# A change to a kernel

A Trainium2 kernel in raw Bass. Each change is traced through the code before it is run; then its result is given, and at the end why.

## The inputs

From the reference program:

~~~python
D_MODEL = 1024
BATCH = 1
SEQ = 512
DEPTH = 2
CONF_WIDTH = 512
CONF_KERNEL = 31
SC_WIDTH = 512
SC_KERNEL = 3
MLA_HEADS = 8
QK_NOPE = 64
QK_ROPE = 32
V_HEAD = 64
Q_LORA = 384
KV_LORA = 256
MLA_WIDTH = MLA_HEADS * V_HEAD
ROPE_THETA = 10000.0
Q_BLOCK = 128
N_BRANCH = 3
LN_EPS = 1e-5
RMS_EPS = 1e-6
DEEPNORM_ALPHA = (2 * DEPTH) ** 0.25
DEEPNORM_BETA = (8 * DEPTH) ** -0.25
ADA_SCALE = 0.5
IN_SIZES = (2 * CONF_WIDTH, CONF_WIDTH, 3 * SC_WIDTH, SC_WIDTH, Q_LORA, KV_LORA, QK_ROPE, MLA_WIDTH, N_BRANCH * D_MODEL)
D_IN = 2 * CONF_WIDTH + CONF_WIDTH + 3 * SC_WIDTH + SC_WIDTH + Q_LORA + KV_LORA + QK_ROPE + MLA_WIDTH + N_BRANCH * D_MODEL
CTX_LEN = 256
GRID_W = 64
N_MIXERS = 2
EXPAND = 2
D_INNER = EXPAND * D_MODEL
MLSTM_HEADS = 4
MLSTM_HEAD_DIM = D_INNER // MLSTM_HEADS
CHUNK = 64
CONV_K = 3
FOURIER_GROUPS = 8
FOURIER_GROUP_DIM = D_INNER // FOURIER_GROUPS
N_MLSTM_LAYERS = (DEPTH + 1) // 2
N_FOURIER_LAYERS = DEPTH // 2
EPS = 1e-6
H = MLSTM_HEADS
def setup_inputs(seed=0):
    out = dict(first_inputs(seed))
    for name, value in second_inputs(seed + 1).items():
        if name != "x":
            out[name + "_2"] = value
    return out
def setup_inputs(seed=0):
    import zlib
    import numpy as np
    out = dict(_drawn_inputs(seed))
    spreads = {}
    factors = {'b_ada': 8.0,
     'conv_a_w': 2.808,
     'conv_a_b': 8.0,
     'ln_a_g': 8.0,
     'ln_a_b': 8.0,
     'q_norm_g': 8.0,
     'kv_norm_g': 8.0,
     'w_uq': 8.0,
     'w_ukv': 4.372,
     'w_c_out': 4.558,
     'm_conv_b_2': 3.446,
     'm_b_i_2': 8.0}
    for name, (base, spread) in spreads.items():
        noise = np.random.default_rng([zlib.crc32(name.encode()), seed]).standard_normal(out[name].shape)
        drawn = base * np.exp(spread * noise) if base else spread * noise
        out[name] = __import__('jax').numpy.asarray(drawn.astype(out[name].dtype))
    for name, factor in factors.items():
        out[name] = (out[name] * factor).astype(out[name].dtype)
    return out
~~~

## The kernel

This version passes the check below. Parts that the changes do not touch are left out, as marked.

~~~python
from contextlib import ExitStack
import numpy as np
import concourse.bass as bass
from concourse import mybir
F32 = mybir.dt.float32
F32R = mybir.dt.float32r
I32 = mybir.dt.int32
ACT = mybir.ActivationFunctionType
ALU = mybir.AluOpType
AX = mybir.AxisListType.X
D = 1024
KT = D // 128
S = 512
# ... lines 14 to 18 left out
QL, KVL = 384, 256
# ... lines 20 to 22 left out
SM_SCALE = (NOPE + ROPE) ** -0.5
# ... lines 24 to 52 left out
for _l in range(L1):
    for _n, _w in (("conv_a_w", NA * TAPS_A), ("conv_a_b", NA), ("ln_a_g", NA), ("ln_a_b", NA),
                   ("conv_b_w", NA * TAPS_B), ("q_norm_g", QL // 128), ("kv_norm_g", KVL // 128),
# ... lines 56 to 80 left out
def program(nc, io, known):
    ctx = ExitStack()
    with ctx:
# ... lines 84 to 92 left out
        R_ADA, R_L, R_B = 84 * KB, 92 * KB, 122 * KB
        R_T, R_Q, R_V, R_C = 138 * KB, 148 * KB, 180 * KB, 196 * KB
        T = 2 * KB
# ... lines 96 to 114 left out
        q_lat, kv_lat = at(R_L, [128, 3, S]), at(R_L + 3 * T, [128, 2, S])
# ... lines 116 to 123 left out
        tmp = [at(R_T + T * i, [128, S]) for i in range(5)]
# ... lines 125 to 144 left out
        eps_ln, eps_rms = at(o_small, [128, 1]), at(o_small + 32, [128, 1])
# ... lines 146 to 156 left out
        banks = [ctx.enter_context(nc.psum_tensor(f"bank{i}", [128, 512], F32)) for i in range(8)]
        x_park = nc.dram_tensor("x_park", [KT, 128, S], F32, kind="Internal").ap()
        pe_done, act_done, dve_done = sem("pe_done"), sem("act_done"), sem("dve_done")
# ... lines 160 to 162 left out
        shift_landed, scale_landed = ([[sem(f"{n}_landed{g}{half}") for half in range(2)] for g in range(4)] for n in ("shift", "scale"))
# ... lines 164 to 267 left out
        def V(name, l=0, j=0, n=1):
            return vec[:, VEC[name, l] + j:VEC[name, l] + j + n]
# ... lines 270 to 434 left out
        def _(act):
# ... lines 436 to 458 left out
            def first_u(j):
# ... lines 460 to 462 left out
                act.activation(uH[:, j, :], x[:, j, :], ACT.Identity, bias=ada[:, 0, j:j + 1], scale=scale1[:, 0, j:j + 1])\
# ... lines 464 to 469 left out
            act.activation(c_t[:], c_in[:], ACT.Tanh, scale=0.5).then_inc(act_done, a("c_tanh"))
# ... lines 471 to 476 left out
            def root_ahead():
                act.activation(spare[:], eps_rms[:], ACT.Sqrt).then_inc(act_done, a())
            def layer_out(l, j):
                act.wait_ge(dve_done, Dn(l, "x_norm", j))
                act.activation(x[:, j, :], x[:, j, :], ACT.Identity, bias=V("ln_b", l, j)).then_inc(act_done, a(l, "y", j))
            def u_high(l, j):
# ... lines 483 to 485 left out
                act.activation(uH[:, j, :], tmp[U_TMP[j % 3]][:], ACT.Identity, bias=scale1[:, 1, j:j + 1]).then_inc(act_done, a(l, "uH", j))
# ... lines 487 to 494 left out
            def summed_square(label, ring, j, ready):
                n = len(ring)
                act.wait_ge(dve_done, ready)
                if j >= n:
                    act.wait_ge(dve_done, Dn(*label, "added", max(j - n, 1)))
                act.activation(ring[j % n][:], x[:, j, :], ACT.Square).then_inc(act_done, a(*label, "sq", j))
            def norm_std(cols, n, label, tmp=tmp, bank=3):
                act.wait_ge(pe_done, P(*label, "sq", n - 1))
                if cols == S:
                    cols = S // 4
                act.activation(tmp[2][:, 0:cols], banks[bank][:, 0:cols], ACT.Sqrt, bias=eps_rms[:], scale=1.0 / (128 * n))\
                    .then_inc(act_done, a(*label, "std"))
            def norm_high(hi, j, cols, shift, label, tmp=tmp):
                act.wait_ge(dve_done, Dn(*label, "scaled", j))
                act.activation(hi[:, j, :], tmp[3 + j % 2][:, 0:cols], ACT.Identity, bias=shift).then_inc(act_done, a(*label, "uH", j))
            def x_source(l, i): return io["x"][i] if l == 0 else x_park[i]
            for l in range(L1):
                for j in range(KT if l else 0):
                    u_high(l, j)
                def park_layer(l):
                    act.wait_ge(act_done, A(l, "y", KT - 1))
                    for j in range(KT):
                        act.dma_start(x_park[j], x[:, j, :]).then_inc(x_parked, 16)
                def evac(dst, bank, label, step, func=ACT.Copy, **kw):
                    act.wait_ge(pe_done, P(*label))
                    act.activation(dst, bank, func, **kw).then_inc(act_done, a(*label))
                    if step is not None:
                        split_to(step + 1 + RING)
                def square(dst, src, label, j, free):
                    if free is not None:
                        act.wait_ge(pe_done, P(*free))
                    act.wait_ge(act_done, A(l, label, j))
                    act.activation(dst, src, ACT.Square).then_inc(act_done, a(l, label + "_sq", j))
                for j in range(3):
                    made_ahead = l and j == 1
                    evac(q_lat[:, j, :], banks[(0, 1, 4)[j]][:], (l, "q_lat", j), B_QL(l) + j if l and j != 1 else None)
                    if made_ahead:
                        for i in range(KT):
                            layer_out(l - 1, i)
                        split_to(B_QL(l) + j + 1 + RING)
                if l == 0:
                    evac(kv_lat[:, 0, :], banks[3][:], (l, "kv_lat", 0), None)
                for j in range(3):
                    square(tmp[U_TMP[j]][:], q_lat[:, j, :], "q_lat", j, None)
                if l:
                    evac(kv_lat[:, 0, :], banks[3][:], (l, "kv_lat", 0), B_KVL(l))
                else:
                    act.wait_ge(dve_done, Dn("rope_angle"))
                    act.activation(rope[64:128, :], tmp[4][64:128, :], ACT.Sin).then_inc(act_done, a("rope_sin"))
                    root_ahead()
                    split_to(2 * RING + 1)
                act.wait_ge(pe_done, P(l, "q_sq", 2))
                act.activation(tmp[2][:, 0:128], banks[2][:, 0:128], ACT.Sqrt, bias=eps_rms[:], scale=1.0 / QL).then_inc(act_done, a(l, "q_std"))
                if l:
                    park_layer(l - 1)
                evac(kv_lat[:, 1, :], banks[6][:], (l, "kv_lat", 1), None)
                for j in range(2):
                    square(tmp[j % 2][:], kv_lat[:, j, :], "kv_lat", j, None)
                for j in range(3):
                    act.wait_ge(dve_done, Dn(l, "qn", j))
# ... lines 555 to 561 stand in the diff
                for h in range(HEADS):
                    evac(qf[0:NOPE, h, :], banks[Q_BANK[h % 4]][0:NOPE, :], (l, "q", h), None)
                    if h in (2, 4):
                        split_to(B_UQ(l) + RING + h // 2)
                    if h == 3:
                        for j in range(2):
                            act.wait_ge(dve_done, Dn(l, "kn", j))
                            act.activation(knH[:, j, :], kv_lat[:, j, :], ACT.Copy).then_inc(act_done, a(l, "knH", j))
                for h in range(HEADS):
                    act.wait_ge(pe_done, P(l, "k", h // 2))
                    act.activation(kf[0:NOPE, h, :], banks[KV_BANK[h // 2 % 2]][NOPE * (h % 2):NOPE * (h % 2 + 1), :], ACT.Copy)\
                        .then_inc(act_done, a(l, "k", h))
                    if h == 3:
                        split_to(B_UQ(l) + RING + 3)
                for t in range(4):
                    evac(v_tok[:, t, :], banks[KV_BANK[t % 2]][:], (l, "v", t), None)
                split_to(B_UKV(l) + 2 + RING)
                unit, scored = [0], [0]
                def exp_unit():
                    u = scored[0]
                    if u == len(UNITS):
                        return
                    scored[0] += 1
                    i, h = UNITS[u]
                    n = (i + 1) * 128
                    act.wait_ge(dve_done, Dn(l, "nmax", u))
                    if u >= 2:
                        act.wait_ge(pe_done, P(l, "probs_t", u - 2))
                    act.activation(prob[:, u % 2, 0:n], banks[3 + u % 2][:, 0:n], ACT.Exp, bias=nb[:, u % 2:u % 2 + 1],
                                   scale=SM_SCALE, accum_out=rs[:, u % 4:u % 4 + 1]).then_inc(act_done, a(l, "exp", u))
                def scale_unit(u):
                    n = (UNITS[u][0] + 1) * 128
                    act.wait_ge(dve_done, Dn(l, "rsum", u))
                    act.activation(prob[:, u % 2, 0:n], prob[:, u % 2, 0:n], ACT.Copy, scale=ri[:, u % 2:u % 2 + 1]).then_inc(act_done, a(l, "scaled", u))
                def o_pair(m):
                    i, c = divmod(m, HEADS // 2)
                    act.wait_ge(pe_done, P(l, "pv", m))
                    if l and m == 0:
                        act.wait_ge(x_parked, 16 * KT)
                    act.activation(o_t[:, c, i * 128:(i + 1) * 128], banks[6 if m % 2 else 2][:, 0:128], ACT.Copy).then_inc(act_done, a(l, "o", m))
                def first_tap(j):
                    act.wait_ge(dve_done, Dn(l, "a", j))
                    act.activation(a_acc[:, j, :], a_pad[:, j, 0:S], ACT.Identity, bias=V("conv_a_b", l, j), scale=V("conv_a_w", l, j * TAPS_A))\
                        .then_inc(act_done, a(l, "tap", j, 0))
                def probs_unit():
                    u = unit[0]
                    i, h = UNITS[u]
                    n = (i + 1) * 128
                    act.wait_ge(pe_done, P(l, "probs_t", u))
                    if u >= 2:
                        act.wait_ge(pe_done, P(l, "pv", u // 2 - 1))
                    act.activation(prob_t[:, u % 2, 0:n], banks[5][:, 0:n], ACT.Copy).then_inc(act_done, a(l, "probs_t", u))
                    unit[0] += 1
                def units(step, middle):
                    if step == 0:
                        middle()
                        exp_unit()
                        return
                    u = unit[0]
                    exp_unit()
# ... lines 622 to 626 left out
                for j in range(NA):
                    def mid(j=j):
# ... lines 629 to 631 left out
                        act.activation(tmp[j % 2][:], banks[0][:], ACT.Tanh, scale=0.5).then_inc(act_done, a(l, "a2", j))
# ... lines 633 to 639 left out
                for j in range(NA):
                    for k, name in enumerate(("xb", "gc", "gb", "bg")):
                        def mid(j=j, k=k, name=name):
# ... lines 643 to 647 left out
                            if name == "bg":
# ... lines 649 to 652 left out
                                act.activation(tmp[0][:], banks[k % 2][:], ACT.Tanh, scale=0.5).then_inc(act_done, a(l, "bg", j))
# ... lines 654 to 657 left out
                for j in range(NA):
                    def mid(j=j):
# ... lines 660 to 664 left out
                        act.activation(tmp[0][:], banks[j % 2][:], ACT.Tanh, scale=0.5).then_inc(act_done, a(l, "ag", j))
                        split_to(B_AG(l) + j + 1 + RING)
                    units(24 + j, mid)
                for j in range(NA):
                    def mid(j=j):
                        act.wait_ge(pe_done, P(l, "cg", j))
                        act.wait_ge(dve_done, Dn(l, "csilu", j - 1) if j else Dn(l, "ag", NA - 1))
                        act.activation(tmp[0][:], banks[j % 2][:], ACT.Tanh, scale=0.5).then_inc(act_done, a(l, "cg", j))
# ... lines 673 to 677 left out
                def c_high(j):
# ... lines 679 to 681 left out
                    act.activation(cH[:, j, :], c_silu[:, j, :], ACT.Copy, scale=0.5).then_inc(act_done, a(l, "cH", j))
                def merge_gate(j, k):
# ... lines 684 to 689 left out
                    act.activation(sig[3 * c + k][:], banks[(3 * c + k) % 2][:], ACT.Tanh, scale=0.5)\
# ... lines 691 to 698 left out
                act.activation(tmp[2][:, 0:128], banks[3][:, 0:128], ACT.Sqrt, bias=eps_ln[:], scale=1.0 / WA).then_inc(act_done, a(l, "a_std"))
# ... lines 700 to 703 left out
                for j in range(NA):
# ... lines 705 to 707 left out
                    act.activation(a_acc[:, j, :], a_acc[:, j, :], ACT.Identity, bias=V("ln_a_b", l, j), scale=V("ln_a_g", l, j))\
                        .then_inc(act_done, a(l, "a_affine", j))
                    act.wait_ge(act_done, A(l, "a_affine", j))
                    act.activation(tmp[j % 2][:], a_acc[:, j, :], ACT.Tanh, scale=0.5).then_inc(act_done, a(l, "a_tanh", j))
                merge_gate(0, 2)
                for j in range(NA):
                    act.wait_ge(dve_done, Dn(l, "a_out", j))
                    act.activation(aH[:, j, :], a_acc[:, j, :], ACT.Copy, scale=0.25).then_inc(act_done, a(l, "aH", j))
# ... lines 716 to 721 left out
                for q in range(4):
# ... lines 723 to 730 left out
                    for c in range(2):
# ... lines 732 to 736 left out
                        act.activation(mH[:, j, :], sig[3 * c][:], ACT.Copy, scale=0.5).then_inc(act_done, a(l, "mH", j))
# ... lines 738 to 768 left out
                act.activation(tmp[2][:, 0:128], banks[3][:, 0:128], ACT.Sqrt, bias=eps_x[:], scale=1.0 / D).then_inc(act_done, a(l, "x_std"))
            split_to(AB["gates", 0] + 1 + RING)
            for j in range(KT):
# ... lines 772 to 774 left out
                act.activation(sq_t[j % 3][:], x[:, j, :], ACT.Square, bias=V("ln_b", L1 - 1, j)).then_inc(act_done, a("n0", "sq", j))
# ... lines 776 to 865 left out
            for h in range(MH):
# ... lines 867 to 902 left out
                for e in range(NC):
                    act.wait_ge(pe_done, P("k", h, e))
                    latents, context = KEY_BANK[e % 2]
                    act.activation(kH[:, e, CTX:], banks[latents][:], ACT.Copy, scale=DH ** -0.5).then_inc(act_done, a("kH", h, e))
                    act.activation(kH[:, e, 0:CTX], banks[context][:, 0:CTX], ACT.Copy, scale=DH ** -0.5).then_inc(act_done, a("kcH", h, e))
# ... lines 908 to 941 left out
                for i in range(4):
                    score_out(h, i)
                    if i == 0:
# ... lines 945 to 947 left out
                        act.activation(g_e[0:8, :], g_e[0:8, :], ACT.Ln, bias=ones[0:8, 0:1]).then_inc(act_done, a("g_ln"))
# ... lines 949 to 951 left out
            act.activation(m_cols[:, :, 2:4, :], m_cols[:, :, 2:4, :], ACT.Exp, scale=-1.0).then_inc(act_done, a("guard"))
# ... lines 953 to 957 left out
            for h in range(MH):
# ... lines 959 to 964 left out
                def weights_dir(i):
# ... lines 966 to 968 left out
                    for k in range(2):
                        bias = m_cols[:, i, k, 4 * k + h:4 * k + h + 1]
                        act.activation(w_dir[:, k, d0:d1], w_dir[:, k, d0:d1], ACT.Exp, bias=bias).then_inc(act_done, a())
                        spans = [(0, d0)] if k == 0 else [(0, CTX), (d1, SEQ)]
                        for lo, hi in spans:
                            if lo < hi:
                                act.activation(w_dir[:, k, lo:hi], g_row[:, k, lo:hi], ACT.Exp, bias=bias).then_inc(act_done, a())
# ... lines 976 to 982 left out
                def o_tanh(i):
                    act.wait_ge(pe_done, P("o", h, i))
                    act.wait_ge(dve_done, Dn("ya", *divmod(NC * h + i - 1, NC)) if h or i else Dn("m_cols"))
                    act.activation(t2[0][:], banks[0][:], ACT.Tanh, scale=0.5).then_inc(act_done, a("o", h, i))
                    split_to(B_Z(h) + 2 * i + 1 + RING)
                def z_tanh(i):
                    act.wait_ge(pe_done, P("z", h, i))
                    act.activation(t2[1][:], banks[1][:], ACT.Tanh, scale=0.5).then_inc(act_done, a("z", h, i))
# ... lines 991 to 997 left out
                def y_high(c):
# ... lines 999 to 1001 left out
                    act.activation(yH[:, c, :], t2[2 + c % 2][:], ACT.Copy, scale=0.25).then_inc(act_done, a("yH", h, c))
# ... lines 1003 to 1019 left out
                act.activation(h_sd[:], h_mv[:, :, 1], ACT.Sqrt, bias=eps_rms[:]).then_inc(act_done, a("h_std", h))
# ... lines 1021 to 1062 left out
            def fz_evac(g):
# ... lines 1064 to 1066 left out
                act.activation(f_b[:], banks[5][:, 0:HP], ACT.Copy, scale=V("not_first")).then_inc(act_done, a("f_b", g))
                if g + 1 == FG:
                    half_out()
                for c in range(2):
# ... lines 1071 to 1075 left out
                    act.activation(f_s[c][:], banks[c][:], ACT.Tanh, scale=0.5).then_inc(act_done, a("fz", g, c))
                    split_to(B_FZ(g) + c + 1 + RING)
            def fy_high(g):
                for c in range(2):
# ... lines 1080 to 1083 left out
                    act.activation(fyH[:, 2 * g + c, :], f_s[c][:], ACT.Copy, scale=0.5).then_inc(act_done, a("fyH", g, c))
            def half_out():
                act.wait_ge(dve_done, Dn("half_y"))
                act.activation(half_yH[:], half_t[:], ACT.Copy, scale=0.5).then_inc(act_done, a("half_yH"))
# ... lines 1088 to 1112 left out
        def _(dve):
            def wd(*label):
                dve.wait_ge(dve_done, Dn(*label) if label else cd.n)
            def wa(*label):
                dve.wait_ge(act_done, A(*label))
            def wp(*label):
                dve.wait_ge(pe_done, P(*label))
# ... lines 1120 to 1123 left out
            def low_of(scale, dst, src, hi, *label):
                dve.scalar_tensor_tensor(dst, src, scale, hi.bitcast(F32), ALU.mult, ALU.subtract).then_inc(dve_done, d(*label))
# ... lines 1126 to 1128 left out
            dve.memset(eps_rms[:], RMS_EPS).then_inc(dve_done, d("consts"))
# ... lines 1130 to 1140 left out
            def ada_folded(row, bias, first, n, slot):
                for m in range(4):
                    part, at = slice(32 * m, 32 * (m + 1)), 16 * slot
                    dve.tensor_tensor(ada[part, row, first:first + n], banks[7][part, at + m:at + 4 * n:4],
                                      V("b_ada", bias, first, n)[part, :], ALU.add).then_inc(dve_done, d())
# ... lines 1146 to 1173 left out
            r_freq, r_phase, r_quarter, r_sign = (V("rope", 0, i)[64:128, :] for i in range(4))
            def scaled_vectors():
                for l in range(L1):
                    for name, n in (("conv_a_w", NA * TAPS_A), ("conv_b_w", NA * TAPS_B)):
                        dve.tensor_scalar(V(name, l, 0, n), V(name, l, 0, n), 0.5, None, ALU.mult).then_inc(dve_done, d())
                for name, n, by in (("m_conv_w", 16 * 9, 0.5), ("m_conv_b", 16, 0.5), ("m_skip", 16, 2.0)):
                    dve.tensor_scalar(V(name, 0, 0, n), V(name, 0, 0, n), by, None, ALU.mult).then_inc(dve_done, d())
# ... lines 1181 to 1199 left out
            def first_out(g):
                wp("first_rows", g)
                dve.tensor_copy(first_rows[g][:], banks[7][:, 0:128]).then_inc(dve_done, d("first_rows", g))
                wp("first_columns", g)
                shift, scale = (banks[7][:, at:at + 64:32] for at in (128, 192))
                dve.tensor_tensor(ada[:, 0, 2 * g:2 * g + 2], shift, V("b_ada", 0, 2 * g, 2), ALU.add).then_inc(dve_done, d())
                dve.tensor_tensor(scale1[:, 0, 2 * g:2 * g + 2], scale, scale1[:, 1, 2 * g:2 * g + 2], ALU.add).then_inc(dve_done, d("first_out", g))
# ... lines 1207 to 1215 left out
            dve.tensor_scalar(scale1[:, 1, :], V("b_ada", 0, KT, KT), 1.0, None, ALU.add).then_inc(dve_done, d())
# ... lines 1217 to 1226 left out
            def norm_scales(row, g):
# ... lines 1228 to 1230 left out
                dve.tensor_tensor(scale1[:, 1, :], scale1[:, 0, :], V("norm_g", 0, KT * g, KT), ALU.mult).then_inc(dve_done, d())
            def norm_recip(cols, label, tmp=tmp):
                wa(*label, "std")
                if cols == S:
                    dve.reciprocal(tmp[2][:, 0:S // 4], tmp[2][:, 0:S // 4]).then_inc(dve_done, d(*label, "rstd"))
                    wp(*label, "spread")
                    return
                dve.reciprocal(tmp[2][:, 0:cols], tmp[2][:, 0:cols]).then_inc(dve_done, d())
                wd()
            def norm_parts(tiles, hi, lo, js, cols, shift, label, tmp=tmp, ready=None, rstd=None):
# ... lines 1241 to 1244 left out
                for j in js:
# ... lines 1246 to 1249 left out
                    dve.scalar_tensor_tensor(tmp[3 + j % 2][:, 0:cols], tiles[:, j, :], scale1[:, 1, j:j + 1],
                                             rstd[:] if rstd else tmp[2][:, 0:cols], ALU.mult, ALU.mult).then_inc(dve_done, d(*label, "scaled", j))
# ... lines 1252 to 1254 left out
            def x_norm(l, j):
                dve.scalar_tensor_tensor(x[:, j, :], x[:, j, :], V("ln_g", l, j), banks[6][:], ALU.mult, ALU.mult).then_inc(dve_done, d(l, "x_norm", j))
# ... lines 1257 to 1262 left out
            def input_scales(l):
# ... lines 1264 to 1266 left out
                dve.tensor_tensor(scale1[:, 0, :], scale1[:, 1, :], V("ln_g", l - 1, 0, KT), ALU.mult).then_inc(dve_done, d())
                wd()
                dve.tensor_tensor(scale1[:, 1, :], scale1[:, 1, :], V("ln_b", l - 1, 0, KT), ALU.mult).then_inc(dve_done, d())
# ... lines 1270 to 1273 left out
                dve.memset(gate_w[:].bitcast(F32), 0.0).then_inc(dve_done, d("gates_clear"))
            def frames():
                dve.memset(grid_pad[:], 0.0).then_inc(dve_done, d("frames"))
            def spread_gates(h):
                b = AB["gates", h]
                dve.wait_ge(weights_lo, b + 1)
                if h:
                    wp("gate_k", h - 1, NC - 1)
                wd()
                for n, src in enumerate((w_hi[b % RING], w_lo[b % RING])):
                    v = src[:, 0:12 * 16].bitcast(F32).rearrange("p (t g) -> p t g", g=16)
                    for k in range(2):
                        o = 64 * n + 32 * k
                        dve.tensor_copy(gate_w[:, :, o:o + 8], v[:, :, 8 * k:8 * k + 8]).then_inc(dve_done, d())
                cd.also("gate_w", h)
            for l in range(L1):
                if l == 0:
                    wd()
                    dve.wait_ge(vec_landed, 16)
                    rope_angle()
                    dve.wait_ge(ident_landed, 16)
                    dve.wait_ge(causal_landed, 16)
                    fold_table()
                    scaled_vectors()
                    wa("rope_sin")
                    dve.tensor_scalar(rope[64:128, :], rope[64:128, :], r_sign, None, ALU.mult).then_inc(dve_done, d("rope"))
                for j in range(KT + 1 if l else 0):
                    if j < KT:
                        if j >= 3:
                            wd(l, "uL", j - 3)
                        dve.scalar_tensor_tensor(tmp[U_TMP[j % 3]][:], x[:, j, :], scale1[:, 0, j:j + 1], banks[6][:], ALU.mult, ALU.mult)\
                            .then_inc(dve_done, d(l, "u", j))
                    if j:
                        wa(l, "uH", j - 1)
                        dve.scalar_tensor_tensor(uL[:, j - 1, :], tmp[U_TMP[(j - 1) % 3]][:], scale1[:, 1, j - 1:j], uH[:, j - 1, :].bitcast(F32),
                                                 ALU.add, ALU.subtract).then_inc(dve_done, d(l, "uL", j - 1))
                for j in range(KT if l else 0):
                    x_norm(l - 1, j)
                products(B_QL(l) + 1)
                products(B_QL(l) + 3)
                wa(l, "q_std")
                dve.reciprocal(tmp[2][:, 0:128], tmp[2][:, 0:128]).then_inc(dve_done, d(l, "q", "rstd"))
                wp(l, "q", "spread")
                for j in range(3):
                    dve.scalar_tensor_tensor(q_lat[:, j, :], q_lat[:, j, :], V("q_norm_g", l, j), banks[2][:],
                                             ALU.mult, ALU.mult).then_inc(dve_done, d(l, "qn", j))
                for j in range(3):
                    wa(l, "qnH", j)
                    low(qnL[:, j, :], q_lat[:, j, :], qnH[:, j, :], l, "qnL", j)
                products(B_KR(l))
                def turned_keys(bank):
                    wa(l, "k_rope_low")
                    wd()
                    dve.tensor_tensor(tmp[4][64:128, :], tmp[4][64:128, :], bank[64:128, :], ALU.add).then_inc(dve_done, d())
                    wd()
                    dve.tensor_tensor(tmp[3][64:96, :], tmp[4][64:96, :], rope[64:96, :], ALU.mult).then_inc(dve_done, d())
                    wd()
                    dve.tensor_tensor(tmp[4][64:96, :], tmp[4][96:128, :], rope[96:128, :], ALU.mult).then_inc(dve_done, d(l, "k_parts"))
                    wd()
                    for half in (slice(64, 96), slice(96, 128)):
# ... lines 1334 to 1350 stand in the diff
                            wa(l, "knH", j)
                            low(knL[:, j, :], kv_lat[:, j, :], knH[:, j, :], l, "knL", j)
                    if h >= 4:
                        products(B_UQ(l) + h // 2 + 1)
                for h in range(HEADS):
                    dve.tensor_copy(kf[64:128, h, :], tmp[2][64:128, :]).then_inc(dve_done, d(l, "k_pe", h))
                wp(l, "v", 3)
                wd()
                dve.memset(a_pad[:, :, 0:PA], 0.0).then_inc(dve_done, d(l, "a_zero"))
                products(B_UKV(l) + 2)
                unit, scored, conv = [0], [0], [0]
                conv_ready = [0]
                def max_unit():
                    u = scored[0]
                    if u == len(UNITS):
                        return
                    scored[0] += 1
                    i, h = UNITS[u]
                    s = banks[3 + u % 2]
                    wp(l, "s", u)
                    dve.tensor_tensor(s[:, i * 128:(i + 1) * 128], s[:, i * 128:(i + 1) * 128], mask[:], ALU.add).then_inc(dve_done, d())
                    wd()
                    dve.tensor_reduce(mx[:, u % 2:u % 2 + 1], s[:, 0:(i + 1) * 128], AX, ALU.max).then_inc(dve_done, d())
                    wd()
                    dve.tensor_scalar(nb[:, u % 2:u % 2 + 1], mx[:, u % 2:u % 2 + 1], -SM_SCALE, None, ALU.mult)\
                        .then_inc(dve_done, d(l, "nmax", u))
                def row_recip(u):
                    wa(l, "exp", u)
                    if u >= 2:
                        wa(l, "scaled", u - 2)
                    dve.reciprocal(ri[:, u % 2:u % 2 + 1], rs[:, u % 4:u % 4 + 1]).then_inc(dve_done, d(l, "rsum", u))
                def conv_a(n):
                    while n and conv[0] < conv_ready[0] * TAPS_A:
                        j, k = conv[0] // TAPS_A, conv[0] % TAPS_A
                        if k == 0:
                            k, conv[0] = 1, conv[0] + 1
                        if k == 1:
                            wa(l, "tap", j, 0)
                        else:
                            wd(l, "tap", j, k - 1)
                        dve.scalar_tensor_tensor(a_acc[:, j, :], a_pad[:, j, k:k + S], V("conv_a_w", l, j * TAPS_A + k), a_acc[:, j, :],
                                                 ALU.mult, ALU.add).then_inc(dve_done, d(l, "tap", j, k))
                        conv[0] += 1
                        n -= 1
                def units(step, middle):
                    if step == 0:
                        middle()
                        max_unit()
                        products(B_A(l) + 1)
                        return
                    max_unit()
                    row_recip(unit[0])
                    conv_a(taps_of(step))
                    products(B_A(l) + step + 1)
                    middle()
                    unit[0] += 1
                for j in range(NA):
                    units(2 * j, lambda: None)
                    def mid(j=j):
                        wa(l, "a2", j)
                        wp(l, "a1", j)
# ... lines 1412 to 1414 left out
                for j in range(NA):
                    units(8 + 4 * j, lambda: None)
                    def mid(j=j):
                        wa(l, "xb", j)
                        wp(l, "gc", j)
# ... lines 1420 to 1424 left out
                        w = lambda k: V("conv_b_w", l, TAPS_B * j + k)
# ... lines 1426 to 1430 left out
                    def mid(j=j):
                        wp(l, "gb", j)
# ... lines 1433 to 1461 left out
                wp(l, "a_mean")
# ... lines 1463 to 1469 left out
                dve.reciprocal(tmp[2][:, 0:128], tmp[2][:, 0:128]).then_inc(dve_done, d(l, "a", "rstd"))
                wp(l, "a", "spread")
# ... lines 1472 to 1484 left out
                for j in range(KT):
# ... lines 1486 to 1491 left out
                    for jj in (j - 1, j):
                        c = 3 * (jj % 2)
                        for k in range(3):
# ... lines 1495 to 1497 left out
                            wp(l, "yb", jj, k)
# ... lines 1499 to 1513 left out
                for j in range(KT):
                    if j == KT // 2:
                        dve.wait_ge(x_back, 16 * (KT // 2) * (l + 1))
                    wp(l, "wo", j)
# ... lines 1518 to 1530 left out
                wp(l, "x_mean")
# ... lines 1532 to 1539 left out
                dve.reciprocal(tmp[2][:, 0:128], tmp[2][:, 0:128]).then_inc(dve_done, d(l, "x", "rstd"))
                wp(l, "x", "spread")
# ... lines 1542 to 1545 left out
            norm_parts(x, uH, uL, range(KT), S, lambda j: ada[:, 2, j:j + 1], ("n0",), ready=lambda j: (L1 - 1, "y", j), rstd=banks[5])
# ... lines 1547 to 1549 left out
            def conv(h, c, first=0, last=12):
                w = lambda k: V("m_conv_w", 0, 9 * (NC * h + c) + k)
                bias = V("m_conv_b", 0, NC * h + c)
# ... lines 1553 to 1566 left out
                for out, src, k in order[first:last]:
                    if out is line and k == 3 or out is grid and k == 0:
                        dve.tensor_scalar(out, src, w(k), bias, ALU.mult, ALU.add).then_inc(dve_done, d())
# ... lines 1570 to 1652 left out
            for bank, lo, hi in ((banks[6], 0, CTX), (banks[7], CTX, SEQ)):
                wa("g_low", lo)
                dve.scalar_tensor_tensor(g_in[0:8, lo:hi], bank[0:8, 0:hi - lo], V("m_b_i")[0:8, :], g_in[0:8, lo:hi],
                                         ALU.add, ALU.add).then_inc(dve_done, d())
                dve.scalar_tensor_tensor(g_z[0:8, lo:hi], bank[32:40, 0:hi - lo], V("m_b_f")[32:40, :], g_z[32:40, lo:hi],
# ... lines 1658 to 1684 left out
            wp("cols")
# ... lines 1686 to 1697 left out
            def weigh(h, i):
# ... lines 1699 to 1714 left out
                dve.reciprocal(den[:, 0:2], den[:, 0:2]).then_inc(dve_done, d())
                wd()
                if h or i:
                    wp("p_t", *divmod(4 * h + i - 1, 4))
# ... lines 1719 to 1734 left out
            for h in range(MH):
# ... lines 1736 to 1739 left out
                def gate_head(i):
                    wa("o", h, i)
                    if i == 0:
                        dve.wait_ge(xc_back, 16 * NC * (h + 1))
                        wp("v_t", h, 5)
# ... lines 1745 to 1749 left out
                    dve.scalar_tensor_tensor(y_b[:, i, :], y_b[:, i, :], V("m_skip", 0, n), t2[1][:], ALU.mult, ALU.mult)\
# ... lines 1751 to 1755 left out
                def centre(i):
                    wp("pv", h, i)
# ... lines 1758 to 1761 left out
                    if h and i == 0:
                        wp("h_t", h - 1, NC - 1)
                    dve.tensor_scalar(h_c[:, i, :], banks[4 + i % 2][:], h_mv[:, i, 0:1], None, ALU.subtract).then_inc(dve_done, d("h_c", h, i))
                def head_out(c):
                    wp("h_t", h, c)
                    t = t2[2 + c % 2][:]
                    wd()
                    dve.scalar_tensor_tensor(t, banks[4 + c % 2][:], V("m_ln_w", 0, NC * h + c), y_a[:, c, :], ALU.mult, ALU.mult)\
# ... lines 1770 to 1798 left out
                dve.reciprocal(h_sd[:], h_sd[:]).then_inc(dve_done, d())
# ... lines 1800 to 1807 left out
                for j in range(KT):
                    if h == MH - 1 and j == KT - 1:
                        add_square(("n1",), sq_t, tmp[3], j - 1)
                    wp("out", h, j)
# ... lines 1812 to 1818 left out
            norm_parts(x, uH, uL, range(KT), S, lambda j: ada[:, 4, j:j + 1], ("n1",), rstd=banks[3])
# ... lines 1820 to 1875 left out
            for j in range(KT):
                if j >= 2:
                    add_square(("nf",), f_s, f_sum, j - 1)
                wp("f_out", j)
# ... lines 1880 to 1882 left out
            for j in range(KT):
                dve.scalar_tensor_tensor(x[:, j, :], x[:, j, :], V("norm_f", 0, j), banks[3][:], ALU.mult, ALU.mult)\
                    .then_inc(dve_done, d("out", j))
        @block.tensor
        def _(pe):
# ... lines 1888 to 1968 left out
            def sum_rows(bank, tile, n, j, label):
                pe.matmul(bank[:], ones[:], tile, start=(j == 0), stop=(j == n - 1)).then_inc(pe_done, p(*label))
            def sum_quarters(bank, tile, first, last, label):
                for j in range(4):
                    mm = pe.matmul(bank[32 * j:32 * j + 32, 0:128], ones[:, 0:32], tile[:, 128 * j:128 * (j + 1)], start=first, stop=last)
                mm.then_inc(pe_done, p(*label))
            def spread(bank, quarters, label):
                pe.wait_ge(dve_done, Dn(*label, "rstd"))
                for j in range(4):
                    row = ident[:, 32 * j:32 * j + 1].to_broadcast([128, 32])
                    for m in range(4):
                        mm = pe.matmul(bank[32 * m:32 * (m + 1), 128 * j:128 * (j + 1)], row, quarters[:, 0:128], start=True, stop=True)
                mm.then_inc(pe_done, p(*label, "spread"))
# ... lines 1982 to 1988 left out
                for k in range(KT):
                    if k == KT // 2 and middle:
                        middle()
                    product(banks[2 + c][:, 0:CTX], *w_at(b, k), cH2[:, k, :], cL2[:, k, :], k == 0, k == KT - 1)
            def norm_sums(js, cols, label, tmp=tmp, bank=3):
                for j in js:
                    pe.wait_ge(act_done, A(*label, "sq", j))
                    if tmp is sq_t:
                        sum_quarters(banks[bank], sq_t[j % 3], j == 0, j == KT - 1, (*label, "sq", j))
                        continue
                    tile = tmp[j % 2]
                    pe.matmul(banks[bank][:, 0:cols], ones[:], tile[:, 0:cols], start=(j == 0), stop=(j == KT - 1))\
                        .then_inc(pe_done, p(*label, "sq", j))
            def sums_of_two(label, total, square):
                pe.wait_ge(dve_done, Dn(*label, "added", KT - 2))
                sum_quarters(banks[3], total, True, False, (*label, "sq_first"))
                pe.wait_ge(act_done, A(*label, "sq", KT - 1))
                sum_quarters(banks[3], square, False, True, (*label, "sq", KT - 1))
            def first_rows_of(g):
                if g:
                    pe.wait_ge(dve_done, Dn("first_out", g - 1))
                for k in range(KT):
                    if k % 4 == 0:
                        pe.wait_ge(shift_landed[g][k // 4], 16)
                        pe.wait_ge(scale_landed[g][k // 4], 16)
                    for j in range(4):
                        tile = ada_first[g][(SHIFT, SCALE)[j // 2]][k // 4][:, k % 4, 128 * (j % 2):128 * (j % 2 + 1)]
                        mm = pe.matmul(banks[7][32 * j:32 * j + 32, 0:128], c_act[:, k, 0:1].to_broadcast([128, 32]), tile,
                                       start=(k == 0), stop=(k == KT - 1))
                mm.then_inc(pe_done, p("first_rows", g))
            def first_columns(g):
                if g == 0:
                    pe.wait_ge(ident_landed, 16)
                pe.wait_ge(dve_done, Dn("first_rows", g))
                pe.transpose(banks[7][:, 128:256], first_rows[g][:], ident[:]).then_inc(pe_done, p("first_columns", g))
            def stay_busy(n):
                for _ in range(n):
                    pe.matmul(banks[5][:, 0:128], ones[:], ones[:], start=True, stop=True)
            pe.wait_ge(dve_done, Dn("c_act"))
            for l in range(L1):
                if l:
                    keep_busy(5, 1)
                    spread(banks[6], tmp[2], (l - 1, "x"))
                    keep_busy(5, 2)
                turn = lambda: spread(banks[2], tmp[2], (l, "q"))
                if l:
                    first_chunks(banks[0:2], B_QL(l), [(l, "q_lat", j) for j in range(2)], lambda k: Dn(l, "uL", k))
                    u_chunk(banks[4], B_QL(l) + 2, (l, "q_lat", 2))
                    u_chunk(banks[3], B_KVL(l), (l, "kv_lat", 0))
                else:
                    first_four([banks[0], banks[1], banks[4], banks[3]], [*((l, "q_lat", j) for j in range(3)), (l, "kv_lat", 0)])
                    u_chunk(banks[6], B_KVL(l) + 1, (l, "kv_lat", 1))
                for j in range(3):
                    pe.wait_ge(act_done, A(l, "q_lat_sq", j))
                    sum_quarters(banks[2], tmp[U_TMP[j]], j == 0, j == 2, (l, "q_sq", j))
                if l:
                    u_chunk(banks[6], B_KVL(l) + 1, (l, "kv_lat", 1), turn)
                key_rope_chunk(l, None if l else turn)
                pe.wait_ge(act_done, A(l, "q_std"))
                for j in range(2):
# ... lines 2049 to 2062 stand in the diff
                        pe.wait_ge(dve_done, Dn(l, "q_pe", h - 4))
                    tiles = [(B_UQ(l) + (3 * h + k) // 8, (3 * h + k) % 8, qnH[:, k, :], qnL[:, k, :]) for k in range(3)]
                    ends = [B_UQ(l) + i for i in range(3) if 3 * h <= 8 * i + 7 < 3 * h + 3]
                    chunk(banks[Q_BANK[h % 4]][:], tiles, (l, "q", h), ends)
                pe.wait_ge(dve_done, Dn(l, "knL", 1))
                b = B_UKV(l)
                for n in range(HEADS // 2):
                    if n == 0:
                        pe.wait_ge(dve_done, Dn(l, "k_rope"))
                    if n >= 2:
                        pe.wait_ge(act_done, A(l, "k", 2 * n - 3))
                    chunk(banks[KV_BANK[n % 2]][:], [(b + k, n, knH[:, k, :], knL[:, k, :]) for k in range(2)], (l, "k", n))
                for t in range(4):
                    pe.wait_ge(act_done, A(l, "v", t - 2) if t >= 2 else A(l, "k", 5 + 2 * t))
                    for k in range(2):
                        vh, vl = (w[(b + k) % RING][:, HEADS * NOPE:] for w in (w_hi, w_lo))
                        xh, xl = knH[:, k, t * 128:(t + 1) * 128], knL[:, k, t * 128:(t + 1) * 128]
                        mm = product(banks[KV_BANK[t % 2]][:], xh, xl, vh, vl, k == 0, k == 1)
                    mm.then_inc(pe_done, p(l, "v", t))
                cp.also("block", b)
                cp.also("block", b + 1)
                unit, scored = [0], [0]
                def score_unit():
                    u = scored[0]
                    if u == len(UNITS):
                        return
                    scored[0] += 1
                    i, h = UNITS[u]
                    if u == 0:
                        pe.wait_ge(act_done, A(l, "v", 3))
                        pe.wait_ge(dve_done, Dn(l, "k_pe", HEADS - 1))
                    if u >= 2:
                        pe.wait_ge(act_done, A(l, "exp", u - 2))
                    pe.matmul(banks[3 + u % 2][:, 0:(i + 1) * 128], qf[:, h, i * 128:(i + 1) * 128],
                              kf[:, h, 0:(i + 1) * 128], start=True, stop=True).then_inc(pe_done, p(l, "s", u))
                def pv_pair(m):
                    i, c = divmod(m, HEADS // 2)
                    pe.wait_ge(act_done, A(l, "probs_t", 2 * m + 1))
                    if m >= 2:
                        pe.wait_ge(act_done, A(l, "o", m - 2))
                    for t in range(i + 1):
                        for e in range(2):
                            h = 2 * c + e
                            mm = pe.matmul(banks[6 if m % 2 else 2][VH * e:VH * (e + 1), 0:128], v_tok[:, t, h * VH:(h + 1) * VH],
                                           prob_t[:, e, t * 128:(t + 1) * 128], start=(t == 0), stop=(t == i))
                    mm.then_inc(pe_done, p(l, "pv", m))
                def turn_unit(u):
                    i, h = UNITS[u]
                    if u:
                        pe.wait_ge(act_done, A(l, "probs_t", u - 1))
                    pe.wait_ge(act_done, A(l, "scaled", u))
                    for t in range(i + 1):
                        mm = pe.transpose(banks[5][:, t * 128:(t + 1) * 128], prob[:, u % 2, t * 128:(t + 1) * 128], ident[:])
                    mm.then_inc(pe_done, p(l, "probs_t", u))
                def units(step, middle):
                    if step == 0:
                        middle()
                        score_unit()
                        return
                    u = unit[0]
# ... lines 2123 to 2174 left out
                for j in range(NA):
# ... lines 2176 to 2178 left out
                    sum_rows(banks[7], a_acc[:, j, :], NA, j, (l, "a_mean_", j))
# ... lines 2180 to 2182 left out
                for j in range(NA):
# ... lines 2184 to 2186 left out
                    sum_quarters(banks[3], a_sq_t[j], j == 0, j == NA - 1, (l, "a_sq", j))
                merge(0, 1, lambda: spread(banks[3], tmp[2], (l, "a")))
# ... lines 2189 to 2217 left out
                sum_rows(banks[6], tmp[3][:], 2, 0, (l, "x_mean_first"))
                pe.wait_ge(dve_done, Dn(l, "r", KT - 1))
                sum_rows(banks[6], x[:, KT - 1, :], 2, 1, (l, "x_mean"))
                for j in range(KT):
                    pe.wait_ge(act_done, A(l, "x_sq", j))
                    sum_quarters(banks[3], sq_t[j % 3], j == 0, j == KT - 1, (l, "x_sq", j))
# ... lines 2224 to 2279 left out
            context_tile(0, lambda: spread(banks[6], tmp[2], (L1 - 1, "x")))
# ... lines 2281 to 2283 left out
            spread(banks[5], tmp[2], ("n0",))
# ... lines 2285 to 2461 left out
            spread(banks[3], tmp[2], ("n1",))
# ... lines 2463 to 2530 left out
            spread(banks[3], f_rstd, ("nf",))
# ... lines 2532 to 2542 left out
def layer_blocks(g, l):
    w = g["w_in"][l]
    sizes = (2 * WA, WA, 3 * WA, WA, QL, KVL, ROPE, WA, 3 * D)
    off = np.concatenate([[0], np.cumsum(sizes)])
    part = {n: w[:, off[i]:off[i + 1]] for i, n in enumerate(("a", "ag", "b", "bg", "q", "kv", "kr", "cg", "mg"))}
    swap = np.r_[ROPE // 2:ROPE, 0:ROPE // 2]
    out = [block_of(t) for t in tiles_of(part["q"])] + [block_of(t) for t in tiles_of(part["kv"])]
# ... lines 2550 to 2574 left out
def vectors_of(g):
# ... lines 2576 to 2581 left out
    for l in range(L1):
        put("conv_a_w", l, taps(g["conv_a_w"][l]))
        put("conv_b_w", l, taps(g["conv_b_w"][l]))
        for n in ("conv_a_b", "ln_a_g", "ln_a_b", "q_norm_g", "kv_norm_g", "ln_g", "ln_b"):
# ... lines 2586 to 2691 left out
~~~

## The check

Each version is built for the chip and then run in the instruction-level simulator with its race detector on. The run must end, and the outputs must be finite and agree with the reference within bounds. A version can fail by a data race, a semaphore race, a deadlock, NaN or inf, wrong values, a read of memory that it has not written, or a refusal by the build. The simulator fills memory that was never written with NaN and refuses most reads of bytes that still belong to an earlier tile. The race detector takes semaphore waits and drains, with what follows from them, as order. Queue order serves between TensorE's matmuls and transposes, except in the row-tile case below; on another engine it does not order a compute instruction's write after an earlier compute instruction's read, whatever the distance. It also counts as data races, when nothing orders them, two engines on one PSUM bank and 32-partition quadrant, reads included; two matmuls from different row tiles of one tiling mode into one bank and quadrant; and two Pool instructions in which different Q7 cores both read or both write the same 16 partitions, the cores being counted from each operand's start partition. A wait on an engine's compute instruction covers its earlier compute instructions. Most reads of SBUF or PSUM bytes last written under another tensor's name are refused, padding included.

## Change 1, to the kernel above

~~~diff
--- before.py
+++ after.py
@@ -555,7 +555,7 @@
                     act.activation(qnH[:, j, :], q_lat[:, j, :], ACT.Copy).then_inc(act_done, a(l, "qnH", j))
                 split_to(B_KVL(l) + 2 + RING)
                 act.wait_ge(pe_done, P(l, "kv_sq", 1))
-                act.activation(tmp[0][:, 0:128], banks[2][:, 0:128], ACT.Sqrt, bias=eps_rms[:], scale=1.0 / KVL).then_inc(act_done, a(l, "kv_std"))
+                act.activation(tmp[0][:], banks[2][:], ACT.Sqrt, bias=eps_rms[:], scale=1.0 / KVL).then_inc(act_done, a(l, "kv_std"))
                 act.wait_ge(pe_done, P(l, "k_rope"))
                 act.activation(tmp[4][64:128, :], banks[7][0:64, :], ACT.Copy).then_inc(act_done, a(l, "k_rope_low"))
                 split_to(B_KR(l) + 1 + RING)
@@ -1334,17 +1334,16 @@
                         dve.tensor_tensor(tmp[2][half, :], tmp[3][64:96, :], tmp[4][64:96, :], ALU.add).then_inc(dve_done, d())
                     cd.also(l, "k_rope")
                 wa(l, "kv_std")
-                dve.reciprocal(tmp[0][:, 0:128], tmp[0][:, 0:128]).then_inc(dve_done, d(l, "kv", "rstd"))
+                dve.reciprocal(tmp[0][:], tmp[0][:]).then_inc(dve_done, d())
                 for h in range(HEADS):
-                    if h == 2:
+                    if h == 3:
                         wp(l, "k_rope")
                         turned_keys(banks[7])
                     wp(l, "q", h)
                     dve.tensor_tensor(qf[64:128, h, :], banks[Q_BANK[h % 4]][64:128, :], rope[64:128, :], ALU.mult).then_inc(dve_done, d(l, "q_pe", h))
                     if h == 0:
-                        wp(l, "kv", "spread")
                         for j in range(2):
-                            dve.scalar_tensor_tensor(kv_lat[:, j, :], kv_lat[:, j, :], V("kv_norm_g", l, j), banks[2][:],
+                            dve.scalar_tensor_tensor(kv_lat[:, j, :], kv_lat[:, j, :], V("kv_norm_g", l, j), tmp[0][:],
                                                      ALU.mult, ALU.mult).then_inc(dve_done, d(l, "kn", j))
                     if h == 3:
                         for j in range(2):
@@ -2049,14 +2048,13 @@
                     pe.wait_ge(act_done, A(l, "kv_lat_sq", j))
                     if j == 0:
                         pe.wait_ge(dve_done, Dn(l, "qn", 2))
-                    sum_quarters(banks[2], tmp[j % 2], j == 0, j == 1, (l, "kv_sq", j))
+                    sum_rows(banks[2], tmp[j % 2][:], 2, j, (l, "kv_sq", j))
                 for k in range(3):
                     pe.wait_ge(dve_done, Dn(l, "qnL", k))
                     if k == 0:
                         pe.wait_ge(weights_lo, B_UQ(l) + 1)
                     mm = product(banks[Q_BANK[0]][:], *w_at(B_UQ(l), k), qnH[:, k, :], qnL[:, k, :], k == 0, k == 2)
                 mm.then_inc(pe_done, p(l, "q", 0))
-                spread(banks[2], tmp[0], (l, "kv"))
                 for h in range(1, HEADS):
                     if h >= 4:
                         pe.wait_ge(act_done, A(l, "q", h - 4))
~~~

### Trace

1. Hunks in order.
 - ACT: the `kv_std` Sqrt widens from 128 to 512 columns; it reads `banks[2]` and writes `tmp[0]`.
 - DVE: the reciprocal of `tmp[0]` widens and takes an unlabelled `d()` in place of `(l,"kv","rstd")`. `turned_keys(banks[7])` moves from h == 2 to h == 3. `wp(l, "kv", "spread")` is removed. The `kn` multiplies take `tmp[0][:]` instead of `banks[2][:]`.
 - PE: `sum_quarters` becomes `sum_rows` on bank 2 with n = 2, and `spread(banks[2], tmp[0], (l, "kv"))` is removed.

2. Is the sum right? `sum_rows` issues `pe.matmul(bank[:], ones[:], tile, start=(j == 0), stop=(j == n - 1))`. For j = 0 it starts and for j = 1 it stops, giving 128×512 fp32, which is 2 KiB, one bank. With a full `ones` stationary, every partition holds the sum over 256 rows for its column, and the scale 1/KVL = 1/256 fits. No spreading is needed for the value. The label `kv_sq` j is still incremented, so ACT's wait on `P(l, "kv_sq", 1)` has its increment.

3. Is bank 2 free for the wider write? Its last reader is `qn` 0..2 on DVE; at j == 0 PE does `pe.wait_ge(dve_done, Dn(l, "qn", 2))`. The Sqrt then reads bank 2 after `kv_sq` 1. With the spread gone, the next printed write to bank 2 is `pv` 0. It needs probabilities, which come long after `v` and so after `knH`, itself behind `kn` 1 and the Sqrt.

4. Is the wider `tmp[0]` write safe? `tmp[0]` held the `kv_lat` 0 square, read by `kv_sq` 0; the wait on `kv_sq` 1 covers that earlier PE instruction. Columns 128..511 are written by the Sqrt before the reciprocal, which has `wa(l, "kv_std")`. So the Sqrt's write and the reciprocal's read are ordered.

5. Moving `turned_keys`: at h = 0, 1, 2 only `q_pe` (and at h = 0 `kn`) is done; at h = 3 it runs before `q_pe` 3. PE at h = 7 waits for `q_pe` 3, which needs `k_rope_low` from ACT. That was issued before any `q` evacuation, so there is no cycle. PE's `k` 0 waits for `k_rope`, reached at h = 3. ACT's `knH` waits for `kn` 1 after evacuating `q` 3, and DVE's `wa(l, "knH", j)` at h = 3 follows `kn`. No deadlock shows. The `k_pe` copies read `tmp[2]` after `wp(l, "q", 7)`; that PE instruction followed `q_pe` 3, after the last `tmp[2]` write, so that read stays ordered. The lines giving `Q_BANK` and `KV_BANK` are left out.

6. What went with the removed wait? Before, PE's spread waited on `Dn(l,"kv","rstd")` and DVE waited on `kv spread`, so the reciprocal's completion came before `kn`. Now the DVE stream is:
 - `wa(l, "kv_std")`
 - `dve.reciprocal(tmp[0][:], tmp[0][:]).then_inc(dve_done, d())`
 - h = 0: `wp(l, "q", 0)`
 - `q_pe` 0, writing `qf[64:128, 0, :]`
 - `kn` 0, reading `tmp[0][:]`
 - `kn` 1, reading `tmp[0][:]`

 Does `wp(l, "q", 0)` carry the reciprocal? PE's `q` 0 follows `kv_sq` 1 and waits on `qnL` 0..2 and `weights_lo`. `qnL` 0..2 stand before the reciprocal in DVE's stream, and none of those is raised by it. No `wd()` lies between the reciprocal and `kn` 0; the ones in `turned_keys` are now at h = 3, and at h = 2 they were already too late.

7. Does the Vector queue close that? The Trainium skill's VectorE page says the per-op DRAIN does not make a same-engine read-after-write safe, and that a semaphore is wanted. It also reports that one intervening DVE op removed the stale reads on silicon, and `q_pe` 0 is such an op. That is a measurement of values, while the check takes only semaphore waits and explicit drains as order outside TensorE. The printed code puts `wd()` after a reciprocal read on the same engine, as in `norm_recip` and for `den`. The pair reciprocal-write / `kn`-read of `tmp[0]` is unordered, in layer 0 already.

8. Operands: `tmp[0][:]` as second tensor of `scalar_tensor_tensor` is SBUF fp32 [128, 512], starting at partition 0 like `kv_lat`; legal.

9. Values, bank reuse and liveness hold up. The one fault found is the DVE read of `tmp[0]` by `kn` 0 and 1 with no wait on the reciprocal that writes it. It is present on every schedule, so the forecast is a data race report at layer 0. The doubt left is whether the single instruction between counts as enough distance.

Verdict before the run: it fails with a data race (chance of passing: 12 in 100).

### Result

The version failed with a data race.

~~~text
RaceCondition: Single-core race (core 0)
READ(t67_141312_115) without proper synchronization with prior op WRITE(t67_141312_115) which is DVE instruction #67, but this READ is only synchronized with DVE instructions through #66.
Prior Instruction I-5244 : DVE Reciprocal wait:S[act_done]>=26 out=[dt.float32@t67_141312_115_set:[[512, 128], [1, 512]]] in=[dt.float32@t67_141312_115_set:[[512, 128], [1, 512]]]  update:S[dve_done]++1
Current Instruction I-5247 : DVE TensorScalarPtr out=[dt.float32@t49_100352_97_set:[[1024, 128], [1, 512]]] in=[dt.float32@t49_100352_97_set:[[1024, 128], [1, 512]], dt.float32@t89_204800_137_set+175:[[657, 128], [1, 1]], dt.float32@t67_141312_115_set:[[512, 128], [1, 512]]] op0=AluOpType.mult reverse0=False op1=AluOpType.mult reverse1=False apply_transpose=False is_tensor_scalar_addr=False is_scalar_tensor_tensor=True is_tensor_tensor_scan=False negate_second_output=False  update:S[dve_done]++1
~~~

## Trying a fix

Step 6 found it. I-5244, DVE #67, is the reciprocal writing `tmp[0]` (t67_141312_115); I-5247, a `kn` multiply, is ordered only through #66. The removed `wp(l, "kv", "spread")` carried that order; a `wd()` in its place supplies it for both `kn` reads.

~~~diff
--- before.py
+++ after.py
@@ -1343,4 +1343,5 @@
                     dve.tensor_tensor(qf[64:128, h, :], banks[Q_BANK[h % 4]][64:128, :], rope[64:128, :], ALU.mult).then_inc(dve_done, d(l, "q_pe", h))
                     if h == 0:
+                        wd()
                         for j in range(2):
                             dve.scalar_tensor_tensor(kv_lat[:, j, :], kv_lat[:, j, :], V("kv_norm_g", l, j), tmp[0][:],
~~~

The unlabelled `wd()` waits for `cd.n`, which includes the reciprocal and `q_pe` 0. Both are already issued ahead of it on the same engine, so it adds no cycle and changes no count. Both layers get it. The later Activation writes to `tmp[0]` follow `knH`, which waits for `kn` 1. The remaining risk is a fault hidden behind this one, in the move of `turned_keys` or in left-out bank assignments; the printed waits show none. Chance of passing: 93 in 100.

The patched version passed the check.

The run confirms the cause for the simulator; the patched version was not run on a chip. The `wd()` cures the fault and keeps the whole change. It also makes `kn` 0 wait for `q_pe` 0, which it does not need. No other printed place needs the same mend. "Both layers get it" rests on `L1`, whose value is left out.

## Why change 1 failed

The rule comes from the stated check: a read needs a wait or drain that covers the write, even within one engine other than TensorE. Before the change the order ran through TensorE: `spread` waited on the reciprocal's label, and VectorE then waited on the spread and read bank 2, not `tmp[0]`.

On the chip it is unsettled: the Trainium skill's VectorE page says the pipeline flush does not make such a read safe, but reports that one intervening VectorE op removed the stale reads it measured. Not run there.

The trace in hindsight. The forecast was right, and step 6 decided it. Its claim on `weights_lo` rests on left-out lines, since the increment of that semaphore is not printed; the message confirms the outcome. Step 5 says that `Q_BANK` and `KV_BANK` are left out, so bank reuse stood open. The patched version differs from the failing one by one `wd()` only, and its pass settles for the simulator the full-width sum, the later `turned_keys` and the bank reuse, taken together. The last doubt, whether one instruction between is distance enough, is settled for the checker: it is not.

To carry over. When a change drops a round trip through another engine and lets an instruction of any engine but TensorE read an earlier result of its own engine directly, check that a wait or drain that covers that producer replaces the removed waits; an unrelated instruction or a wait on older work in between does not satisfy the checker.
